# A change to a kernel

A Trainium2 kernel in raw Bass. Each change is traced through the code before it is run; then its result is given, and at the end why.

## The inputs

From the reference program:

~~~python
D_MODEL = 1024
BATCH = 1
SEQ = 256
DEPTH = 2
GRID_W = 64
CTX_LEN = 256
Q_BLOCK = 128
ROPE_BASE = 10000.0
EPS = 1e-6
MLA_HEADS = 8
MLA_NOPE = 64
MLA_ROPE = 32
MLA_QK = MLA_NOPE + MLA_ROPE
MLA_V = 64
MLA_Q_RANK = 384
MLA_KV_RANK = 256
GQA_HEADS = 8
GQA_KV_HEADS = 2
GQA_GROUP = GQA_HEADS // GQA_KV_HEADS
GQA_DIM = 64
FOUR_GROUPS = 4
FOUR_GROUP_DIM = 128
FOUR_WIDTH = FOUR_GROUPS * FOUR_GROUP_DIM
D_FF = 2816
CONV_W = 3
N_BRANCH = 3
KV_COLS = MLA_KV_RANK + MLA_ROPE + 2 * GQA_KV_HEADS * GQA_DIM
Q_COLS = MLA_Q_RANK + GQA_HEADS * GQA_DIM
FOUR_START = KV_COLS + Q_COLS
GATE_START = FOUR_START + FOUR_WIDTH
IN_COLS = GATE_START + N_BRANCH * D_MODEL
A_HEADS = 8
A_HEAD_DIM = 64
A_WIDTH = A_HEADS * A_HEAD_DIM
DILATED_PATTERNS = ((128, 1), (512, 4), (2048, 16))
A_HALF_STEPS = 64
A_BLOCK = 64
REL_BUCKETS = 32
REL_MAX_DISTANCE = 1024
B_HEADS = 4
B_KEY_DIM = 128
B_VAL_DIM = 256
B_K_WIDTH = B_HEADS * B_KEY_DIM
B_V_WIDTH = B_HEADS * B_VAL_DIM
CHUNK = 32
def setup_inputs(seed=0):
    out = dict(first_inputs(seed))
    for name, value in second_inputs(seed + 1).items():
        if name != "x":
            out[name + "_2"] = value
    return out
def setup_inputs(seed=0):
    import zlib
    import numpy as np
    out = dict(_drawn_inputs(seed))
    spreads = {}
    factors = {'ctx': 2.968,
     'b_mod': 3.808,
     'g_norm1': 8.0,
     'g_norm2': 6.056,
     'g_cq': 8.0,
     'g_ckv': 8.0,
     'g_qn_mla': 8.0,
     'g_kn_mla': 8.0,
     'g_qn_gqa': 8.0,
     'g_kn_gqa': 8.0,
     'conv_b': 8.0,
     'gla_gate_up_2': 2.674,
     'gla_gate_bias_2': 7.741,
     'gla_norm_2': 28.764,
     'hgrn_lower_bounds_2': 8.0,
     'hgrn_norm_2': 25.542,
     'rel_bias_2': 8.0}
    for name, (base, spread) in spreads.items():
        noise = np.random.default_rng([zlib.crc32(name.encode()), seed]).standard_normal(out[name].shape)
        drawn = base * np.exp(spread * noise) if base else spread * noise
        out[name] = __import__('jax').numpy.asarray(drawn.astype(out[name].dtype))
    for name, factor in factors.items():
        out[name] = (out[name] * factor).astype(out[name].dtype)
    return out
~~~

## The kernel

This version passes the check below. Parts that the changes do not touch are left out, as marked.

~~~python
from contextlib import ExitStack
import concourse.bass as bass
import numpy as np
from concourse import mybir
F32 = mybir.dt.float32
F32R = mybir.dt.float32r
U32 = mybir.dt.uint32
ALU = mybir.AluOpType
ACT = mybir.ActivationFunctionType
AX = mybir.AxisListType
P = 128
D = 1024
KD = D // P
SEQ = 256
# ... lines 15 to 17 left out
HEADS = 8
# ... lines 19 to 22 left out
AT_CQ, AT_QG, AT_FOUR, AT_GATE = 544, 928, 1440, 1952
# ... lines 24 to 26 left out
KF = D_FF // P
# ... lines 28 to 46 left out
DIFFS = 2 * SEQ - 1
BUCKETS = 32
MASKED = -1e30
RING = 2
PAIRS = 2
MERGE_ROWS = 18
SLOT = MERGE_ROWS * P
COLS = 256
CHUNK8 = KD * COLS
# ... lines 56 to 58 left out
GEMM_BANKS = 4
# ... lines 60 to 64 left out
FIRST_MOD = 2 * D // COLS
MOD_CHUNKS = MOD // COLS
MOD_STRIPS = 4
MOD_ROWS = 32 * (MOD_STRIPS - 1) + 2
MOD_FILLS = [16 * t + i for t in range(4) for i in (1, 3, 6, 8, 11, 13)]
FIRST_LOADS, OTHER_LOADS = 3, 35
X_UPDATES = 48
class Units:
    def __init__(self):
        self.turn, self.made, self.reads = 0, 0, [0] * GEMM_BANKS
# ... lines 75 to 80 left out
    def event(self):
        self.made += 1
        return self.made_now()
    def made_now(self):
        return self.made if self.loop is None else self.loop[0] * self.loop[1] + self.made
    def reads_now(self, b, back=0):
        n = self.reads[b] - back
        return n if self.loop is None or not self.loop[2][b] else self.loop[0] * self.loop[2][b] + n
# ... lines 89 to 93 left out
    def leave(self, times):
        _, events, per, made, reads = self.loop
        assert self.made - made == events and [a - b for a, b in zip(self.reads, reads)] == per
        self.made = made + times * events
        self.reads = [r + times * p for r, p in zip(reads, per)]
        self.loop = None
class Tally:
    def __init__(self, sem):
        self.sem, self.n, self.loop = sem, 0, None
    def next(self, by=1):
        self.n += by
        return self.now()
# ... lines 106 to 110 left out
    def leave(self, times):
        _, per, n = self.loop
        assert self.n - n == per, (self.n - n, per)
        self.n, self.loop = n + times * per, None
class Ring:
    def __init__(self, sems):
        self.n, self.landed = 0, [Tally(s) for s in sems]
    def next(self, loads=1):
        s = self.n % RING
        self.n += 1
        return s, self.landed[s].next(16 * loads)
# ... lines 122 to 138 left out
def two_block_kernel(nc, a, out):
    ctx = ExitStack()
    with ctx:
        def sb(name, shape, dt=F32):
            return ctx.enter_context(nc.sbuf_tensor(name, shape, dt))
        def sem(name):
            return ctx.enter_context(nc.semaphore(name))
        pb = [ctx.enter_context(nc.psum_tensor(f"bank{i}", [P, 512], F32)) for i in range(8)]
        x_tok = sb("x_tok", [P, 4, D])
# ... lines 148 to 155 left out
        mod_gain = sb("mod_gain", [P, DEPTH, 2, KD, 2])
        eps = sb("eps", [P, 4])
        small = sb("small", [P, 96])
        lbv = sb("lbv", [P, 3, C_HEADS])
        SIZES = (RING * SLOT, 2 * PAIRS * SLOT, 2 * KD * 512, 24576)
        RAW, SPLIT, ACTS, X = (sum(SIZES[:i]) for i in range(4))
# ... lines 162 to 173 left out
        def view(at, *shape):
            return shaped(rows(P, at, int(np.prod(shape))), shape)
# ... lines 176 to 181 left out
        raw_w = view(RAW, RING, SLOT)
        w_co, w_fi = parts("weights", SPLIT, PAIRS, SLOT)
        hT = parts("normed", ACTS, KD, 512)
        squares = view(X, 4 * D)
        xn = view(X + 4096, 2, D)
        affine = view(X + 6144, 2, KD, P)
# ... lines 188 to 193 stand in the diff
        diff_sb = rows(HEADS, X + 21136, DIFFS)
        kT = view(SPLIT, 9, 512)
        latq = view(SPLIT + 5120, 3, 512)
        w_uq_sb = view(SPLIT + 6656, 3, 768)
        o_both = rounded("branch_out", X, 4, 2, KD * P).rearrange("p t s (k n) -> p t s k n", k=KD)
        oT = [o_both[:, :, s] for s in range(2)]
# ... lines 200 to 202 left out
        proj = view(X + 8192, 4, AT_GATE)
# ... lines 204 to 241 left out
        biasH = view(X + 6144, 2, HEADS, SEQ)
# ... lines 243 to 246 left out
        oa = view(X + 14848, 2, 512)
        ya = view(X + 17408, 4, P)
        c_in = [view(X + 17920 + i * 3072, 6, 512) for i in range(2)]
        C_Q, C_K, C_G, C_V = 0, 1, 3, 5
        gate_dram = nc.dram_tensor("gate_rows", [2 * DEPTH, 2 * KD, P], F32, kind="Internal").ap()
        diff_dram = nc.dram_tensor("bias_by_distance", [HEADS, DIFFS], F32, kind="Internal").ap()
# ... lines 253 to 258 stand in the diff
        dve_done, act_done = sem("dve_done"), sem("act_done")
        banks_cleared = sem("banks_cleared")
        silu_ready, diff_ready, diff_saved = sem("silu_ready"), sem("diff_ready"), sem("diff_saved")
        mid_ready, mid_coarse = sem("mid_ready"), sem("mid_coarse")
        mod_ready, gates_saved, gates_loaded = sem("mod_ready"), sem("gates_saved"), sem("gates_loaded")
        x_done = sem("x_done")
        roots_ready, xn_ready = sem("roots_ready"), sem("xn_ready")
        h_coarse, h_ready, act_coarse = sem("h_coarse"), sem("h_ready"), sem("act_coarse")
        ukv_loaded, uq_loaded, dft_loaded = sem("ukv_loaded"), sem("uq_loaded"), sem("dft_loaded")
        raw_ready, sq_ready, ssh_ready = sem("raw_ready"), sem("sq_ready"), sem("ssh_ready")
        rsh_ready, nrm_ready = sem("rsh_ready"), sem("nrm_ready")
        scores_done, max_done, exp_done = sem("scores_done"), sem("max_done"), sem("exp_done")
        pT_done, pT_copied, biased = sem("pT_done"), sem("pT_copied"), sem("biased")
        conv_mid, silu_done, m_done = sem("conv_mid"), sem("silu_done"), sem("m_done")
        bias_loaded, up_cleared, up_loaded = sem("bias_loaded"), sem("up_cleared"), sem("up_loaded")
        tri_loaded, ln_loaded, ln_root = sem("tri_loaded"), sem("ln_loaded"), sem("ln_root")
        abs_ready, lng_ready, gate_ready = sem("abs_ready"), sem("lng_ready"), sem("gate_ready")
        d_ready, exps_ready = sem("d_ready"), sem("exps_ready")
        qe_ready, kd_ready, qd_ready = sem("qe_ready"), sem("kd_ready"), sem("qd_ready")
        span2_ready, span3_ready, crossed = sem("span2_ready"), sem("span3_ready"), sem("crossed")
        scan_read, o_sq, y_ready = sem("scan_read"), sem("o_sq"), sem("y_ready")
        f_ready, lb_ready, lb_diff = sem("f_ready"), sem("lb_ready"), sem("lb_diff")
        out_saved = sem("out_saved")
        def kview(w):
            return w.rearrange("(k p) n -> p k n", p=P)
# ... lines 284 to 289 left out
        def _(pe):
            u = Units()
            ring = Ring(landed)
            fine = Tally(fine_ready)
# ... lines 294 to 296 left out
            def weights(loads=1):
                s, v = ring.next(loads)
                pe.wait_ge(landed[s], v)
                return raw_w[:, s, :]
            def release():
                slot_release.append(("mm", u.made))
            def split_weights(k, n, loads=1):
                ring.next(loads)
                p = fine.n % PAIRS
                pe.wait_ge(fine_ready, fine.next())
                slot_release.append(("fine", fine.n))
                return [w[:, p, 0:k * n].rearrange("p (k n) -> p k n", k=k) for w in (w_co, w_fi)]
            def begin():
                b = u.bank()
                if u.loop is not None or u.reads[b] > 1:
                    pe.wait_ge(bank_read[b], u.reads_now(b, 1))
# ... lines 313 to 316 left out
            def evacuated(reads=None):
                for b in range(GEMM_BANKS):
                    if u.reads[b]:
                        pe.wait_ge(bank_read[b], u.reads_now(b) if reads is None else reads[b])
            def seen_next(s, by=1):
                pe.wait_ge(s, seen[s].next(by))
# ... lines 323 to 334 left out
            def transposes(ins, parts_in=P, width=P):
                ps = begin()
                for j, blk in enumerate(ins):
                    w = blk.shape[1]
                    mm = nc.tensor.transpose(ps[0:w, j * width:j * width + parts_in], blk, ident[0:parts_in, 0:parts_in])
                end(mm)
# ... lines 341 to 351 left out
            def token_rows(o, acts, a0, t, w, k_rows, n, first, last):
                for k in range(k_rows):
                    mm = three(o, [v[:, a0 + k, t * P:(t + 1) * P] for v in acts], [v[:, k, 0:n] for v in w],
                               first and k == 0, last and k == k_rows - 1)
                return mm
            def token_product(acts, t, w, n):
                ps = begin()
                end(token_rows(ps[:, 0:n], acts, 0, t, w, KD, n, True, True))
            def latent_product(acts, t, w, k_rows, n, c0):
                ps = begin()
                for k in range(k_rows):
# ... lines 363 to 377 stand in the diff
                    pe.wait_ge(bank_read[mod_copied[-1][0]], mod_copied[-1][1])
                    transposes([mod_row[:, m * P:(m + 1) * P] for m in range(2)], parts_in=MOD_ROWS)
                if not last:
# ... lines 381 to 391 stand in the diff
                        seen_next(h_ready)
                        token_product(hT, t - 1, w, COLS)
                if project:
                    seen_next(h_ready)
                    token_product(hT, nt - 1, w, COLS)
                else:
                    pe.wait_ge(h_ready, seen[h_ready].next(nt))
            def project(l):
                full = items_of(l)
                for c in range(COLS, AT_GATE, COLS):
                    n = min(COLS, AT_GATE - c)
# ... lines 403 to 407 left out
                projected.append(u.made)
# ... lines 409 to 505 left out
            def fourier(l):
# ... lines 507 to 509 left out
                for j in range(times + 1):
# ... lines 511 to 519 left out
                    if j >= 1:
                        b, n = copied[j - 1]
                        pe.wait_ge(bank_read[b], n)
# ... lines 523 to 527 left out
            def merge(l):
# ... lines 529 to 537 left out
                with pe.Fori(0, KD // 2) as i:
                    enter_loop(i, 12, 14, [3, 4, 3, 4], True)
                    for _ in range(2):
                        first = split_weights(MERGE_ROWS, P, 3)
                        for b in range(2):
                            gate([(first, 8 * b + k) for k in range(KD)])
                        second = split_weights(MERGE_ROWS, P, 4)
# ... lines 545 to 567 left out
            def ffn_up(l):
                n = items_of(l) * P
                def pair():
# ... lines 571 to 581 left out
            def ffn_down(l):
                nt = items_of(l)
                made = seen[m_done].n
                with pe.Fori(0, D // COLS) as i:
                    enter_loop(i, nt, 3 + nt, [1] * 4, True)
                    k0, accs = 0, []
                    for part, rows in enumerate(DOWN_ROWS):
                        w = split_weights(rows, COLS)
                        pe.wait_ge(m_done, made + k0 + rows)
                        for t in range(nt):
                            if part == 0:
                                accs.append(begin())
# ... lines 594 to 596 left out
                        if part < 3:
                            end(mm)
                        k0 += rows
                    leave_loop(D // COLS)
                seen[m_done].next(KF)
            pe.wait_ge(first_loaded, 16 * FIRST_LOADS)
# ... lines 603 to 620 stand in the diff
                attend(l)
                if l == 0:
                    mod_chunk(last=True)
                    gate_transposes()
                fourier(l)
                merge(l)
                mix_out(l)
                norm(items_of(l))
                ffn_up(l)
                ffn_down(l)
            def turn_x(*updates):
                for t in range(2):
                    pe.wait_ge(x_done, updates[t])
                    for half in range(2):
                        transposes([x_tok[:, t, k * P:(k + 1) * P] for k in range(4 * half, 4 * half + 4)])
                evacuated()
# ... lines 637 to 774 left out
        def _(act):
            u = Units()
            ring = Ring(landed)
# ... lines 778 to 785 left out
            act.dma_start(x_tok[:, 0:2, :], a["x"][0].rearrange("(t p) d -> p t d", p=P)).then_inc(x_loaded, 16)
            act.dma_start(x_tok[:, 2:4, :], a["ctx"][0].rearrange("(t p) d -> p t d", p=P)).then_inc(x_loaded, 16)
            def take():
                b = u.bank()
                act.wait_ge(gemm_done, u.event())
                return b, pb[b]
            def skip(n=1):
                for _ in range(n):
                    u.bank()
                    u.event()
            def read(ins, b):
                ins.then_inc(bank_read[b], 1)
# ... lines 798 to 800 left out
            def settle():
                act.wait_ge(act_done, done.now())
            def evacuated():
                for b in range(GEMM_BANKS):
                    if u.reads[b]:
                        act.wait_ge(bank_read[b], u.reads_now(b))
            def seen_next(s, by=1):
                act.wait_ge(s, seen[s].next(by))
# ... lines 809 to 832 left out
            def squares_of_x(nt, updates=None):
                for t in range(nt):
                    if updates:
                        act.wait_ge(x_done, updates - nt + t + 1)
                    step(nc.scalar.activation(squares[:, t * D:(t + 1) * D], x_tok[:, t, :], ACT.Square, accum_out=small[:, t:t + 1]))
            def norm(l, second, nt, updates):
                if updates:
                    sqrt_table()
                    squares_of_x(nt, updates)
                settle()
                nc.scalar.activation(small[:, 4:4 + nt], small[:, 0:nt], ACT.Sqrt, scale=1.0 / D,
                                     bias=eps[:, 0:1]).then_inc(roots_ready, 1)
                if l == second == 0:
                    split(CHUNK8)
                act.wait_ge(mod_ready, 1 if l == second == 0 else 2)
                before = seen[h_ready].n
                for t in range(nt):
                    if t >= 2:
                        act.wait_ge(h_ready, before + t - 1)
                    b, ps = take()
                    for k in range(4):
                        m = nc.scalar.activation(affine[:, t % 2, k, :], ps[:, k * P:(k + 1) * P], ACT.Identity,
                                                 scale=mod_gain[:, l, second, k, t // 2:t // 2 + 1],
                                                 bias=mod_t[:, l, 3 * KD * second + k, t // 2:t // 2 + 1])
                        if k < 3:
                            step(m)
                    read(m, b)
                    act.wait_ge(bank_read[b], u.reads_now(b))
# ... lines 861 to 866 stand in the diff
                        if t >= 1:
                            copy_out(proj[:, t - 1, 0:COLS], n=COLS)
                if not second:
                    copy_out(proj[:, nt - 1, 0:COLS], n=COLS)
                seen[h_ready].next(nt)
            def project(l):
                full = items_of(l)
                for c in range(COLS, AT_GATE, COLS):
                    n = min(COLS, AT_GATE - c)
                    if c + COLS < AT_GATE:
                        split(KD * min(COLS, AT_GATE - c - COLS))
                    for t in range(4):
# ... lines 879 to 881 left out
                        elif m > 0:
                            skip()
# ... lines 884 to 968 left out
            def heads_loop(heads, p_sb, pT_sb, keys_of, s_in, fill, fills, after):
                made = []
                for i in range(heads + 2):
                    if i < heads:
# ... lines 973 to 978 left out
                        nc.scalar.activation(p_sb[:, J % 2, 0:nk], src, ACT.Exp, bias=small[:, 48 + J % 4:49 + J % 4],
                                             accum_out=small[:, 52 + J % 4:53 + J % 4]).then_inc(exp_done, 1)
                    if i >= 2:
# ... lines 982 to 984 left out
                        if i >= 4:
                            act.wait_ge(gemm_done, made[i - 4])
# ... lines 987 to 1002 left out
            def merge(l):
                n = items_of(l) * P
                act.wait_ge(gates_saved, 16)
                with act.Fori(0, KD // 2) as i:
# ... lines 1007 to 1009 left out
                    for f in range(2):
                        split(SLOT, 4)
                        for br in range(3):
# ... lines 1013 to 1017 left out
                            act.wait_ge(bank_read[b1], u.reads_now(b1))
# ... lines 1019 to 1026 left out
            def ffn_up(l):
# ... lines 1028 to 1035 left out
                def pair(f, used):
                    split(CHUNK8)
                    act.wait_ge(mid_ready, used)
                    taps = [middle(conv_a, j, f + j) for j in range(2)]
                    split(CHUNK8)
                    for j, (b, v) in enumerate(taps):
                        act.wait_ge(bank_read[b], v)
# ... lines 1043 to 1057 left out
            def ffn_down(l):
                nt = items_of(l)
                with act.Fori(0, D // COLS) as i:
                    u.enter(i, nt, 3 + nt)
                    ring.enter(i, [1] * 4)
                    coarse.enter(i, 4)
                    for part in range(4):
                        split(AFTER_DOWN[part])
                        if part < 3:
                            u.event()
                    skip(nt)
                    for c in (u, ring, coarse):
                        c.leave(D // COLS)
            seen[mid_ready].next()
            copy_out(cols[:, C_SHEET, 0:2 * KD], n=2 * KD)
            evacuated()
            nc.scalar.activation(sil_c[:, :, :], cols[:, C_SHEET, 0:2 * KD].rearrange("p (s k) -> p k s", s=2),
# ... lines 1075 to 1085 stand in the diff
                project(l)
                act.wait_ge(diff_saved, 16)
                latents(l)
                heads_prep(l)
                attend(l)
                if l == 0:
                    mod_chunk(last=True)
                    skip()
                split(SLOT, 3)
# ... lines 1095 to 1098 left out
                norm(l, 1, items_of(l), updates)
# ... lines 1100 to 1122 left out
            def exponentials(d, unit):
# ... lines 1124 to 1127 left out
                nc.scalar.activation(inv, mid, ACT.Exp, scale=-unit).then_inc(exps_ready, 1)
                nc.scalar.activation(last, last, ACT.Exp, scale=unit).then_inc(exps_ready, 1)
                nc.scalar.activation(spans[d], spans[d], ACT.Exp, scale=unit).then_inc(exps_ready, 1)
                act.wait_ge(exps_ready, n + 1)
                nc.scalar.activation(mid, mid, ACT.Exp, scale=unit).then_inc(exps_ready, 1)
                act.wait_ge(exps_ready, n + 3)
                nc.scalar.activation(run, run, ACT.Exp, scale=unit).then_inc(exps_ready, 1)
# ... lines 1135 to 1258 left out
        def _(dve):
# ... lines 1260 to 1262 left out
            slots = [0]
# ... lines 1264 to 1266 left out
            def take():
                b = u.bank()
                dve.wait_ge(gemm_done, u.event())
                return b, pb[b]
            def skip(n=1):
                for _ in range(n):
                    u.bank()
                    u.event()
            def read(ins, b):
                ins.then_inc(bank_read[b], 1)
# ... lines 1277 to 1279 left out
            def settle():
                dve.wait_ge(dve_done, done.now())
# ... lines 1282 to 1284 left out
            def evacuated():
                for b in range(GEMM_BANKS):
                    if u.reads[b]:
                        dve.wait_ge(bank_read[b], u.reads_now(b))
            def seen_next(s, by=1):
                dve.wait_ge(s, seen[s].next(by))
            def copy_out(dst, m=P, n=512):
                b, ps = take()
                read(nc.vector.tensor_copy(dst, ps[0:m, 0:n]), b)
            def fine(size):
                s, p = slots[0] % RING, coarse.n % PAIRS
                slots[0] += 1
                dve.wait_ge(coarse_ready, coarse.next())
                nc.vector.tensor_tensor(w_fi[:, p, 0:size], raw_w[:, s, 0:size], w_co[:, p, 0:size].bitcast(F32),
                                        ALU.subtract).then_inc(fine_ready, 1)
            def fine_of(acts, k0, k, t0, t):
                b, ps = take()
                seen_next(act_coarse)
                read(nc.vector.tensor_tensor(acts[1][:, k0:k0 + k, t0:t0 + t],
                                             ps[:, 0:k * t].rearrange("p (k t) -> p k t", k=k),
                                             acts[0][:, k0:k0 + k, t0:t0 + t].bitcast(F32), ALU.subtract), b)
            def split_here(parts, src):
                link(nc.vector.tensor_copy(parts[0], src))
# ... lines 1308 to 1314 stand in the diff
            def mod_out(unit, l, c, n):
                b, ps = made(unit)
                at = slice(2 * c, 2 * (c + n))
                bias = cols[:, 5, l * MOD_TILES + 2 * c:l * MOD_TILES + 2 * (c + n)]
                bias = bias.rearrange("p (m s) -> p m s", s=1).to_broadcast([P, 2 * n, 2])
                strips = ps[:, 0:2 * n * P].rearrange("p (m j r) -> p m r j", m=2 * n, j=MOD_STRIPS)[:, :, 0:2, :]
                link(nc.vector.tensor_reduce(mod_t[:, l, at, :], strips, AX.X, ALU.add))
                read(nc.vector.tensor_tensor(mod_t[:, l, at, :], mod_t[:, l, at, :], bias, ALU.add), b)
            filled, noted = [FIRST_MOD], [FIRST_MOD]
            def mod_units(last=False):
                units = [later()] if noted[0] > FIRST_MOD else []
                noted[0] += 1
                return units if last else units + [later()]
            def mod_chunk(units=None, last=False):
                units = units or mod_units(last)
                if filled[0] > FIRST_MOD:
                    mod_out(units[0], *divmod(filled[0] - 1, MOD_CHUNKS), 1)
                if not last:
                    slots[0] += 1
                    filled[0] += 1
                    b, ps = made(units[-1])
                    read(nc.vector.tensor_copy(mod_row, ps[0:MOD_ROWS, 0:COLS]), b)
            def gains(l, second):
                sec, g = (4, T_G2) if second else (1, T_G1)
# ... lines 1339 to 1365 stand in the diff
                    m = nc.vector.tensor_scalar(affine[:, t % 2, k, :], ps[:, (k - 4) * P:(k - 3) * P],
                                                mod_gain[:, l, second, k, t // 2:t // 2 + 1],
                                                mod_t[:, l, 3 * KD * second + k, t // 2:t // 2 + 1], ALU.mult, ALU.add)
# ... lines 1369 to 1375 stand in the diff
                seen_next(h_coarse)
                nc.vector.tensor_tensor(hT[1][:, :, at], affine[:, t % 2, :, :], hT[0][:, :, at].bitcast(F32),
                                        ALU.subtract).then_inc(h_ready, 1)
            def project(l):
                full = items_of(l)
                for c in range(COLS, AT_GATE, COLS):
                    n = min(COLS, AT_GATE - c)
                    if c + COLS < AT_GATE:
                        fine(KD * min(COLS, AT_GATE - c - COLS))
                    for t in range(4):
# ... lines 1386 to 1388 left out
                        elif m > 0:
                            skip()
            def latents(l):
# ... lines 1392 to 1396 left out
                used = []
# ... lines 1398 to 1408 left out
                for t in range(4):
                    if t >= 2:
                        dve.wait_ge(gemm_done, used[t - 2])
# ... lines 1412 to 1417 left out
                    m.then_inc(xn_ready, 1)
# ... lines 1419 to 1425 left out
            def heads_prep(l):
                tiles = prep_tiles(l)
                def sums_of(which, kind):
                    heads, d = (GQA_HEADS_OF[kind], GQA_DIM) if which else (HEADS, MLA_QK)
                    seen_next(sq_ready)
                    nc.vector.tensor_reduce(small[:, 8 * which:8 * which + heads],
                                            nrm[which][:, 0:heads * d].rearrange("p (h d) -> p h d", h=heads),
                                            AX.X, ALU.add).then_inc(ssh_ready, 1)
                def finish(which, kind, t):
# ... lines 1435 to 1452 left out
                    if t < 2:
                        link(m)
                        half = rope.shape[3]
# ... lines 1456 to 1477 left out
                for s, (kind, t) in enumerate(tiles):
# ... lines 1479 to 1485 left out
                    chunks = [mod_units()] if l == 0 else []
# ... lines 1487 to 1508 left out
            def heads_loop(heads, keys_of, dst, bias, fill, fills, after):
                for i in range(heads + 3):
                    if i < heads:
# ... lines 1512 to 1515 left out
                        if bias is not None:
                            if i >= 2:
                                dve.wait_ge(exp_done, J - 2)
                            nc.vector.scalar_tensor_tensor(out=s_sb[:, J % 2, :], in0=src, scalar=A_DIM ** -0.5, in1=bias(i),
                                                           op0=ALU.mult, op1=ALU.add).then_inc(biased, 1)
# ... lines 1521 to 1542 left out
            def merge(l):
                n = items_of(l) * P
                with dve.Fori(0, KD // 2) as i:
# ... lines 1546 to 1548 left out
                    for f in range(2):
# ... lines 1550 to 1558 left out
                        for br in range(3):
                            b, ps = take()
                            dve.wait_ge(bank_read[sigmoids[br][0]], sigmoids[br][1])
                            dst = tmp[:, br - 1, 0:n] if br else y
                            read(nc.vector.tensor_tensor(dst, sg[:, br, 0:n], ps[:, 0:n], ALU.mult), b)
                            dve.wait_ge(bank_read[b], u.reads_now(b))
# ... lines 1565 to 1571 left out
            def add_to_x(use, t, c, s, b, ps, k):
                gates, pieces = gate_b[use], piece[use]
                read(nc.vector.tensor_tensor(pieces[:, k % 2, :], ps[:, 0:COLS], gates[:, s, bass.ds(c, COLS)], ALU.mult), b)
                dve.wait_ge(bank_read[b], u.reads_now(b))
                xs = x_tok[:, t, bass.ds(c, COLS)]
                nc.vector.tensor_tensor(xs, xs, pieces[:, k % 2, :], ALU.add).then_inc(x_done, 1)
# ... lines 1578 to 1586 left out
            def ffn_up(l):
# ... lines 1588 to 1601 left out
                def pair(f):
# ... lines 1603 to 1606 left out
                    for j in range(2):
                        b = taps(f + j + KF, conv_v, j)
                        dve.wait_ge(bank_read[b], u.reads_now(b))
                        seen_next(silu_done)
                        nc.vector.tensor_tensor(mT[:, bass.ds(f + j, 1), 0:n], conv_a[:, j, 0:n], conv_v[:, j, 0:n],
                                                ALU.mult).then_inc(mid_ready, 1)
# ... lines 1613 to 1626 left out
            def ffn_down(l):
                nt = items_of(l)
                with dve.Fori(0, D // COLS) as i:
                    u.enter(i, nt, 3 + nt)
                    coarse.enter(i, 4)
                    for part in range(4):
                        fine(AFTER_DOWN[part])
                        if part < 3:
                            u.event()
                    dve.wait_ge(gates_loaded, 16 * GATE_LOADS[2 * l + 1])
                    for t in range(nt):
                        b, ps = take()
                        add_to_x(1, t, i * COLS, t // 2, b, ps, t)
                    for c in (u, coarse):
                        c.leave(D // COLS)
                n_x[0] += (D // COLS - 1) * nt
                slots[0] += 4 * (D // COLS - 1)
            for b in range(GEMM_BANKS):
                nc.vector.memset(pb[b][:, 0:COLS], 0.0).then_inc(banks_cleared, 1)
            for j, e in enumerate((EPS, MLA_QK * EPS, GQA_DIM * EPS, LN_EPS)):
# ... lines 1647 to 1669 stand in the diff
                    dve.wait_ge(diff_saved, 16)
                heads_prep(l)
                attend(l)
                if l == 0:
                    mod_chunk(last=True)
                    copy_out(gate_rows, 2 * KD)
                    evacuated()
                    for layer, second in ((0, 1), (1, 0)):
                        step(gains(layer, second))
                    gains(1, 1).then_inc(mod_ready, 1)
                fine(SLOT)
# ... lines 1681 to 1684 left out
                norm(l, 1, items_of(l))
# ... lines 1686 to 1701 left out
            def decays(d, g):
# ... lines 1703 to 1722 left out
                nc.vector.tensor_tensor(far[:, :, 0:8:7], far[:, :, 1:7:5], total[:, :, 1:7:5], ALU.add).then_inc(d_ready, 1)
            def factors(d, scan, q, k):
                run, mid, last, inv, span2, _ = decay[d]
                dve.wait_ge(exps_ready, 5 * scan + 4)
                step(nc.vector.tensor_tensor(mid, mid, q, ALU.mult))
                nc.vector.tensor_tensor(inv, inv, k, ALU.mult).then_inc(qe_ready, 1)
# ... lines 1729 to 1738 left out
            def scan_scores(d):
                b, ps = take()
                if masked:
                    dve.wait_ge(bank_read[masked[-1][0]], masked[-1][1])
# ... lines 1743 to 1750 left out
            def scan_norm(V, f0, gain0, gates, root):
                nv = V // P
                units = GROUP * nv
                dve.wait_ge(bank_read[root[0]], root[1])
# ... lines 1755 to 1767 left out
            def mixer_out(following):
                for c in range(D // COLS):
# ... lines 1770 to 1781 left out
                    if c % 2 == 1:
                        evacuated()
                        for t in range(2):
                            at, half = 16 + 12 * t + 6 * (c // 2), slice((c - 1) * COLS, (c + 1) * COLS)
                            step(nc.vector.bn_stats(small[:, at:at + 6], x_tok[:, t, half]))
            def layer_norm(l):
                settle()
                dve.wait_ge(ln_loaded, 32 * (l + 1))
                for t in range(2):
                    nc.vector.bn_aggr(small[:, 72 + 2 * t:74 + 2 * t], small[:, 16 + 12 * t:28 + 12 * t]).then_inc(ln_root, 1)
# ... lines 1792 to 1797 left out
                    nc.vector.tensor_tensor(xs, xs, lnb[:, 1, :], ALU.add).then_inc(x_done, 1)
# ... lines 1799 to 1814 left out
            def turned_out(i):
# ... lines 1816 to 1820 left out
                dve.wait_ge(bank_read[b], u.reads_now(b))
# ... lines 1822 to 1864 left out
            def forget(g):
                c = c_in[g % 2]
                evacuated()
                for d in range(2):
# ... lines 1869 to 1873 left out
                    nc.vector.tensor_scalar(c[:, C_K + d, :], c[:, C_G + d, :], -1.0, 1.0, ALU.mult, ALU.add).then_inc(f_ready, 1)
# ... lines 1875 to 1918 left out
        def _(pool):
            loads = [0]
            def load(dst, src):
                pool.dma_start(dst, src).then_inc(loaded, 16)
# ... lines 1923 to 1951 left out
            for l in range(DEPTH):
                if l:
                    pool.wait_ge(x_done, updates)
                else:
                    pool.wait_ge(diff_ready, 1)
                    pool.dma_start(diff_dram, diff_sb).then_inc(diff_saved, 16)
                pool.dma_start(w_ukv_sb, kview(a["w_ukv"][l])).then_inc(ukv_loaded, 16)
                pool.wait_ge(gemm_done, projected[l])
                pool.dma_start(w_uq_sb, kview(a["w_uq"][l])).then_inc(uq_loaded, 16)
# ... lines 1961 to 1963 left out
                if l == 0:
                    pool.wait_ge(mod_ready, 2)
# ... lines 1966 to 1976 left out
                made = KF * l
# ... lines 1978 to 1981 left out
                def fine(f):
                    nc.gpsimd.tensor_tensor(mid(mT_parts[1], f), mid(mT, f), mid(mT_parts[0], f).bitcast(F32),
                                            ALU.subtract).then_inc(m_done, 1)
                pool.wait_ge(mid_ready, made + 2)
                coarse(0)
                with pool.Fori(0, KF - 1) as i:
                    pool.wait_ge(mid_coarse, i + (made + 1))
                    pool.wait_ge(mid_ready, i + (made + 3))
                    coarse(i + 1)
                    fine(i)
                pool.wait_ge(mid_coarse, made + KF)
# ... lines 1993 to 2009 left out
            def scan(d, q, k):
                run, _, last, _, _, span3 = decay[d]
                pool.wait_ge(exps_ready, 5 * n_scans[0] + 2)
                nc.gpsimd.tensor_tensor(last, last, k, ALU.mult).then_inc(kd_ready, 1)
                pool.wait_ge(exps_ready, 5 * n_scans[0] + 5)
                nc.gpsimd.tensor_tensor(run, run, q, ALU.mult).then_inc(qd_ready, 1)
                n_scans[0] += 1
                far = spans[d][:, 1, :].rearrange("p (h c) -> p h c", h=GROUP)
                for src, t in ((last, d), (run, 1 - d)):
                    pool.wait_ge(kd_ready if src is last else qd_ready, n_scans[0])
# ... lines 2020 to 2032 left out
            for t in range(2):
                pool.wait_ge(x_done, updates + 3 + t)
                pool.dma_start(out[0, t * P:(t + 1) * P, :], x_tok[:, t, :]).then_inc(out_saved, 16)
            pool.wait_ge(out_saved, 32)
        @block.sync
        def _(sp):
            n = [0]
            kinds = {"mm": gemm_done, "fine": fine_ready}
            def load(pieces):
                if n[0] >= RING:
                    kind, v = slot_release[n[0] - RING]
                    sp.wait_ge(kinds[kind], v)
                fill(n[0] % RING, pieces)
                n[0] += 1
            def fill(s, pieces):
                at = 0
                for src in pieces:
                    k, w = src.shape[1], src.shape[2]
                    sp.dma_start(raw_w[:, s, at:at + k * w].rearrange("p (k n) -> p k n", k=k), src).then_inc(landed[s], 16)
                    at += k * w
            def stream(times, slots, pieces_of):
                first = n[0]
                for j in range(slots):
                    load(pieces_of(0, j))
                per = slot_release[first + slots][1] - slot_release[first][1]
                with sp.Fori(1, times) as i:
                    for j in range(slots):
                        kind, v = slot_release[first + slots + j - RING]
                        sp.wait_ge(kinds[kind], i * per + (v - per))
                        fill((first + j) % RING, pieces_of(i, j))
                n[0] += slots * (times - 1)
            def chunks(w, start, end):
# ... lines 2065 to 2076 stand in the diff
                        chunks(w_mod[later], 0, MOD)
                def merge_pieces(i, j):
                    c = i * (2 * P) + (j // 2) * P
                    gate = [w_in[:, :, bass.ds(c + (AT_GATE + b * D), P)] for b in range(3)]
                    if j % 2 == 0:
                        return [gate[0], gate[1], gate[2][:, 0:2, :]]
# ... lines 2083 to 2085 left out
                chunks(w_o, COLS, D)
# ... lines 2087 to 2111 left out
def constants():
# ... lines 2113 to 2115 left out
    norm = 1.0 / np.sqrt(SEQ * P)
# ... lines 2117 to 2126 left out
    half, exact = BUCKETS // 2, BUCKETS // 4
# ... lines 2128 to 2163 left out
~~~

## The check

Each version is built for the chip and then run in the instruction-level simulator with its race detector on. The run must end, and the outputs must be finite and agree with the reference within bounds. A version can fail by a data race, a semaphore race, a deadlock, NaN or inf, wrong values, a read of memory that it has not written, or a refusal by the build. The simulator fills memory that was never written with NaN and refuses most reads of bytes that still belong to an earlier tile. The race detector takes semaphore waits and drains, with what follows from them, as order. Queue order serves between TensorE's matmuls and transposes, except in the row-tile case below; on another engine it does not order a compute instruction's write after an earlier compute instruction's read, whatever the distance. It also counts as data races, when nothing orders them, two engines on one PSUM bank and 32-partition quadrant, reads included; two matmuls from different row tiles of one tiling mode into one bank and quadrant; and two Pool instructions in which different Q7 cores both read or both write the same 16 partitions, the cores being counted from each operand's start partition. A wait on an engine's compute instruction covers its earlier compute instructions. Most reads of SBUF or PSUM bytes last written under another tensor's name are refused, padding included.

## Change 1, to the kernel above

~~~diff
--- before.py
+++ after.py
@@ -188,6 +188,8 @@
         sheets = view(X + 16000, len(SHEET_ROWS), P)
         first_rows = rows(MOD_ROWS, X + 8192, 2 * D)
         mod_row = rows(MOD_ROWS, X + 24192, COLS)
+        first_w = [view(at, CHUNK8) for at in [RAW + s * SLOT for s in range(RING)] + [SPLIT + s * SLOT for s in range(2 * PAIRS)]
+                   + [ACTS + s * CHUNK8 for s in range(FIRST_MOD - RING - 2 * PAIRS)]]
         onehot_sb = rows(BUCKETS, X + 20096, DIFFS)
         rel_sb = rows(BUCKETS, X + 20608, HEADS)
         lncount_sb = rows(HEADS, X + 20624, DIFFS)
@@ -253,6 +255,7 @@
         first_loaded = sem("first_loaded")
         x_loaded, loaded = sem("x_loaded"), sem("loaded")
         landed = [sem(f"weights_landed{i}") for i in range(RING)]
+        first_landed = [sem(f"first_landed{i}") for i in range(RING, FIRST_MOD)]
         coarse_ready, fine_ready = sem("coarse_ready"), sem("fine_ready")
         gemm_done = sem("gemm_done")
         bank_read = [sem(f"bank_read{i}") for i in range(GEMM_BANKS)]
@@ -363,15 +366,34 @@
                     mm = nc.tensor.matmul(ps[:, 0:n], acts[:, k, t * P:(t + 1) * P], w[:, k, c0:c0 + n],
                                           start=(k == 0), stop=(k == k_rows - 1))
                 end(mm)
-            def mod_product():
-                w = weights()[:, 0:CHUNK8].rearrange("p (k n) -> p k n", k=KD)
+            def mod_product(w=None):
+                own = w is None
+                w = (weights()[:, 0:CHUNK8] if own else w).rearrange("p (k n) -> p k n", k=KD)
                 ps = begin()
                 for k in range(KD):
                     strip = 32 * (k % MOD_STRIPS)
                     mm = nc.tensor.matmul(ps[strip:strip + 2, 0:COLS], sil_c[:, k, :], w[:, k, :],
                                           start=(k < MOD_STRIPS), stop=(k >= KD - MOD_STRIPS))
                 end(mm)
-                release()
+                if own:
+                    release()
+            def first_product(c):
+                if c < RING:
+                    mod_product()
+                else:
+                    pe.wait_ge(first_landed[c - RING], 16)
+                    mod_product(first_w[c])
+                b = (u.turn - 1) % GEMM_BANKS
+                first_copied.append((b, u.reads[b]))
+            def first_transposes(pair):
+                for b, n in first_copied[2 * pair:2 * pair + 2]:
+                    pe.wait_ge(bank_read[b], n)
+                transposes([first_rows[:, m * P:(m + 1) * P] for m in range(4 * pair, 4 * pair + 4)], parts_in=MOD_ROWS)
+            def xn_transposes(t):
+                seen_next(xn_ready)
+                for half in range(2):
+                    transposes([xn[:, t % 2, k * P:(k + 1) * P] for k in range(4 * half, 4 * half + 4)])
+            first_copied = []
             mod_copied = []
             def mod_chunk(last=False):
                 if mod_copied:
@@ -381,11 +403,10 @@
                     mod_product()
                     b = (u.turn - 1) % GEMM_BANKS
                     mod_copied.append((b, u.reads[b]))
-            def norm(nt, project=False):
+            def norm(nt, project=False, started=0):
                 for t in range(nt):
-                    seen_next(xn_ready)
-                    for half in range(2):
-                        transposes([xn[:, t % 2, k * P:(k + 1) * P] for k in range(4 * half, 4 * half + 4)])
+                    if t >= started:
+                        xn_transposes(t)
                     if project and t == 1:
                         w = split_weights(KD, COLS)
                     if project and t >= 1:
@@ -603,18 +624,23 @@
             pe.wait_ge(banks_cleared, GEMM_BANKS)
             transposes([sheets[0:2 * KD, C_SHEET, :]], parts_in=2 * KD)
             pe.wait_ge(silu_ready, 1)
-            for _ in range(FIRST_MOD):
-                mod_product()
+            for c in range(5):
+                first_product(c)
             pe.wait_ge(loaded, 16 * OTHER_LOADS)
             for s in range(C_SHEET):
                 transposes([sheets[0:SHEET_ROWS[s], s, :]], parts_in=SHEET_ROWS[s])
-            evacuated()
-            for c in range(FIRST_MOD // 2):
-                transposes([first_rows[:, m * P:(m + 1) * P] for m in range(4 * c, 4 * c + 4)], parts_in=MOD_ROWS)
             ps = begin()
             end(nc.tensor.matmul(ps[0:HEADS, 0:DIFFS], rel_sb, onehot_sb, start=True, stop=True))
+            first_transposes(0)
+            first_transposes(1)
+            first_product(5)
+            first_product(6)
+            first_transposes(2)
+            xn_transposes(0)
+            first_product(7)
+            first_transposes(3)
             for l in range(DEPTH):
-                norm(4, project=True)
+                norm(4, project=True, started=int(l == 0))
                 project(l)
                 latents(l)
                 heads_prep(l)
@@ -861,6 +887,8 @@
                     settle()
                     nc.scalar.copy(hT[0][:, 0:4, t * P:(t + 1) * P], affine[:, t % 2, 0:4, :]).then_inc(h_coarse, 1)
                     skip()
+                    if t == l == second == 0:
+                        skip(2)
                     if not second:
                         if t == nt - 1:
                             split(CHUNK8)
@@ -1075,11 +1103,11 @@
                                  ACT.Silu).then_inc(silu_ready, 1)
             act.wait_ge(x_loaded, 32)
             squares_of_x(4)
-            skip(FIRST_MOD)
-            [ring.next() for _ in range(FIRST_MOD)]
+            skip(5)
+            [ring.next() for _ in range(RING)]
             for s in range(C_SHEET):
                 copy_out(cols[:, s, 0:SHEET_ROWS[s]], n=SHEET_ROWS[s])
-            skip(FIRST_MOD // 2 + 1)
+            skip(6)
             updates = 0
             for l in range(DEPTH):
                 norm(l, 0, 4, updates)
@@ -1308,7 +1336,7 @@
                 return nc.vector.tensor_tensor(parts[1], src, parts[0].bitcast(F32), ALU.subtract)
             def later():
                 b = u.bank()
-                return b, u.event()
+                return b, u.event(), u.reads_now(b)
             def made(unit):
                 dve.wait_ge(gemm_done, unit[1])
                 return unit[0], pb[unit[0]]
@@ -1339,27 +1367,33 @@
                 gain = cols[:, 2 * l, g:g + KD].rearrange("p (k s) -> p k s", s=1).to_broadcast([P, KD, 2])
                 return nc.vector.scalar_tensor_tensor(out=mod_gain[:, l, second, :, :], in0=mod_t[:, l, sec * KD:(sec + 1) * KD, :],
                                                       scalar=1.0, in1=gain, op0=ALU.add, op1=ALU.mult)
-            def norm(l, second, nt):
+            def xn_of(t):
+                nc.vector.tensor_scalar(xn[:, t % 2, :], x_tok[:, t, :], small[:, 8 + t:9 + t], None, ALU.mult).then_inc(xn_ready, 1)
+            def norm_begin(nt):
                 seen_next(roots_ready)
                 link(nc.vector.reciprocal(small[:, 8:8 + nt], small[:, 4:4 + nt]))
+            def norm(l, second, nt, first=None):
                 used = []
+                if first is None:
+                    norm_begin(nt)
                 for t in range(nt):
                     if t >= 2:
                         dve.wait_ge(gemm_done, used[t - 2])
-                    nc.vector.tensor_scalar(xn[:, t % 2, :], x_tok[:, t, :], small[:, 8 + t:9 + t], None,
-                                            ALU.mult).then_inc(xn_ready, 1)
-                    if t == 0 and l == second == 0:
-                        fine(CHUNK8)
+                    if t >= 2 or first is None:
+                        xn_of(t)
                     if t >= 1:
-                        norm_out(l, t - 1, second, used)
+                        norm_out(l, t - 1, second, used, first if t == 1 else None)
                 norm_out(l, nt - 1, second, used)
                 if not second:
                     fine(CHUNK8)
                     skip()
-            def norm_out(l, t, second, used):
-                skip()
-                b, ps = take()
-                used.append(u.made)
+            def norm_out(l, t, second, used, unit=None):
+                if unit is None:
+                    skip()
+                    unit = later()
+                b, ps = made(unit)
+                reads = unit[2]
+                used.append(unit[1])
                 if t >= 1 and not second:
                     skip()
                 for k in range(4, 8):
@@ -1369,7 +1403,7 @@
                     if k < 7:
                         step(m)
                 read(m, b)
-                dve.wait_ge(bank_read[b], u.reads_now(b))
+                dve.wait_ge(bank_read[b], reads)
                 settle()
                 at = slice(t * P, (t + 1) * P)
                 link(nc.vector.tensor_copy(hT[0][:, 4:8, at], affine[:, t % 2, 4:8, :]))
@@ -1647,23 +1681,38 @@
                 step(nc.vector.memset(eps[:, j:j + 1], e))
             nc.vector.memset(small[:, 95:96], 0.0).then_inc(mid_ready, 1)
             skip()
-            for c in range(FIRST_MOD):
-                slots[0] += 1
+            def first_row(c):
+                if c < RING:
+                    slots[0] += 1
                 copy_out(first_rows[:, c * COLS:(c + 1) * COLS], MOD_ROWS, COLS)
+            for c in range(5):
+                first_row(c)
             skip(C_SHEET)
             evacuated()
-            for c in range(0, FIRST_MOD, 2):
-                mod_out(later(), 0, c, 2)
-            evacuated()
+            dve.wait_ge(loaded, 16 * OTHER_LOADS)
+            b, ps = take()
+            read(nc.vector.tensor_tensor(diff_sb, ps[0:HEADS, 0:DIFFS], lncount_sb, ALU.add), b)
+            dve.wait_ge(bank_read[b], u.reads_now(b))
+            nc.vector.memset(small[:, 95:96], 0.0).then_inc(diff_ready, 1)
+            mod_out(later(), 0, 0, 2)
+            mod_out(later(), 0, 2, 2)
+            first_row(5)
+            first_row(6)
+            mod_out(later(), 0, 4, 2)
+            dve.wait_ge(x_loaded, 32)
+            norm_begin(4)
+            xn_of(0)
+            fine(CHUNK8)
+            xn_of(1)
+            skip()
+            first_unit = later()
+            first_row(7)
+            mod_out(later(), 0, 6, 2)
+            settle()
+            dve.wait_ge(bank_read[(u.turn - 1) % GEMM_BANKS], u.reads_now((u.turn - 1) % GEMM_BANKS))
             gains(0, 0).then_inc(mod_ready, 1)
-            b, ps = take()
-            read(nc.vector.tensor_copy(diff_sb, ps[0:HEADS, 0:DIFFS]), b)
-            dve.wait_ge(bank_read[b], u.reads_now(b))
-            dve.wait_ge(loaded, 16 * OTHER_LOADS)
-            nc.vector.tensor_tensor(diff_sb, diff_sb, lncount_sb, ALU.add).then_inc(diff_ready, 1)
-            dve.wait_ge(x_loaded, 32)
             for l in range(DEPTH):
-                norm(l, 0, 4)
+                norm(l, 0, 4, None if l else first_unit)
                 project(l)
                 latents(l)
                 if l == 0:
@@ -2065,12 +2114,17 @@
                 for c in range(start, end, COLS):
                     load([w[:, :, c:min(c + COLS, end)]])
             w_mod = [kview(a["w_mod"][l]) for l in range(DEPTH)]
-            chunks(w_mod[0], 0, FIRST_MOD * COLS)
+            chunks(w_mod[0], 0, RING * COLS)
+            for c in range(RING, FIRST_MOD):
+                if c == FIRST_MOD - 1:
+                    chunks(kview(a["w_in"][0]), 0, COLS)
+                sp.dma_start(first_w[c].rearrange("p (k n) -> p k n", k=KD),
+                             w_mod[0][:, :, c * COLS:(c + 1) * COLS]).then_inc(first_landed[c - RING], 16)
             for l in range(DEPTH):
                 w_in = kview(a["w_in"][l])
                 w_br = [kview(a[w][l]) for w in ("w_br_mla", "w_br_gqa", "w_four")]
                 w_o, w_up, w_down = kview(a["w_o"][l]), kview(a["w_up"][l]), kview(a["w_down"][l])
-                chunks(w_in, 0, AT_GATE)
+                chunks(w_in, COLS if l == 0 else 0, AT_GATE)
                 if l == 0:
                     chunks(w_mod[0], FIRST_MOD * COLS, MOD)
                     for later in range(1, DEPTH):
~~~

### Trace

1. Hunks, in order.
 - `first_w`: eight CHUNK8 views over RAW, SPLIT and ACTS.
 - `first_landed`: six new semaphores, for chunks 2..7.
 - PE: `mod_product(w)`, `first_product`, `first_transposes`, `xn_transposes`, `first_copied`.
 - PE `norm(..., started)` and a reordered preamble: products 0-4, sheets, bias matmul, transposes 0 and 1, products 5 and 6, transposes 2, xn 0, product 7, transposes 3.
 - ACT: `skip(2)` inside norm, `skip(5)`, two ring steps, `skip(6)`.
 - DVE: `later()` also returns a read count. `xn_of` and `norm_begin` are split out, and `norm_out` takes a unit.
 - DVE preamble: same order as PE. `diff_sb` is formed by one add, and `gains(0, 0)` now stands last.
 - SP: two ring chunks, direct loads 2..7, with the first `w_in` chunk placed before load 7.

2. Space. SLOT = 18*128 = 2304 and CHUNK8 = 2048, so RAW = 0, SPLIT = 4608, ACTS = 13824, X = 22016. FIRST_MOD = 8. `first_w[2..5]` sit at SPLIT + 0, 1, 2 and 3 slots; `first_w[6]` and `[7]` sit at ACTS + 0 and + 2048. Each view fits its area. PE waits `first_landed[c - RING] >= 16` before each read, so the bytes are written first, under the view's own name.

3. Can a weight split overwrite a chunk still in use? ACT's first `split(CHUNK8)` writes pair 0 in SPLIT. Before it, ACT copied the sheets, and `take()` waited for sheet transposes that PE issues after product 4. Chunks 2, 3 and 4 are finished by then. Pair 0 cannot touch the fourth slot (chunk 5) under either a grouped or an interleaved layout: its fine part is slot 1 or slot 2. The split of pair 1 comes at t = 3, after gemm waits that cover product 5. That closes it.

4. Can `hT` overwrite chunks 6 and 7? ACT's first write of `hT` comes after `act.wait_ge(mod_ready, 1)`. That increment follows `mod_out(later(), 0, 6, 2)`, whose gemm wait covers product 7. The same wait protects `first_rows` (X+8192) from the copies into `proj`.

5. Ring counts. ACT takes two ring steps, so its next split expects slot 0 at 32. SP loads chunks 0 and 1, then `w_in` as n = 2 into slot 0, making 32. SP waits for `slot_release[0]`, the event of product 0. DVE's `slots` is 2, slot 0 as well. `w_in` has 8 chunks up to column 1952: one early, seven from COLS. The counts match.

6. Units, with S sheets, numbering turns from 0. PE: cols 0; products 1..5; sheets 6..5+S; bias 6+S; transposes 7+S and 8+S; products 9+S and 10+S; transposes 11+S; xn halves 12+S and 13+S; product 14+S; transposes 15+S.
 ACT: copies cols, skips 5, copies S, skips 6 (6+S..11+S), takes 12+S, skips 13+S, then skips 2.
 DVE: skips cols, copies five, skips S, takes 6+S, uses 7+S and 8+S, copies 9+S and 10+S, uses 11+S, skips 12+S, reserves 13+S as `first_unit`, copies 14+S, uses 15+S. All three agree.

7. Deadlock? PE's xn half 1 reuses the bank of 9+S, product 7 that of 10+S, and transposes 3 that of 11+S; DVE reads all of those before its `fine(CHUNK8)`. That `fine` needs ACT's split, which needs product 0 and a DMA only. Then `first_row(7)` and `mod_out` lead to `mod_ready`, and ACT frees 12+S for PE's turn 16+S. DVE frees 13+S in `norm_out`. No cycle appears.

8. `first_transposes` waits for `first_copied[2*pair:2*pair+2]`; pair 3 gets products 6 and 7, columns 1536..2047. Rows outside the strips hold finite old bank contents, and the reduction picks only rows 0:2 of each 32, so no wrong value enters.

9. `diff_sb`: one PSUM and one SBUF input is legal on VectorE. The wait for `bank_read[b]` stands before the `memset` that raises `diff_ready`, so Pool's DMA is ordered. That wait also covers the earlier memset of `small[:, 95:96]`.

10. xn: `x_loaded >= 32` and `norm_begin`'s `link` precede `xn_of(0)`. ACT's Sqrt does not need `mod_ready`. At t = 2 `used[0]` is `first_unit`'s event, so xn slot 0 is free. The read count saved in `first_unit` stays right, because turns 14+S and 15+S use other banks.

11. Inputs of `gains(0, 0)`: `settle()` and the wait on bank (u.turn-1)%4 cover the last add into `mod_t`; `evacuated()` covers `cols`. Its reads are ordered.

12. Who orders the output of `gains(0, 0)` for its DVE reader? The removed lines after it were a `take()`, a `tensor_copy` with `read`, and `dve.wait_ge(bank_read[b], u.reads_now(b))`. That wait, on a later DVE instruction, covered `gains`. `norm` then also began with a linked reciprocal. Both now stand before `gains`.

13. The new sequence by hand. `gains(0, 0).then_inc(mod_ready, 1)` writes `mod_gain[:, 0, 0, :, :]`. Then comes `norm(0, 0, 4, first_unit)`: `first` is not None, so `norm_begin` is passed over. At t = 0 all three conditions are false. At t = 1 no `xn_of` runs, and `norm_out(0, 0, 0, used, first_unit)` is called. `made(unit)` emits only `dve.wait_ge(gemm_done, unit[1])`, the event of xn half 1, which PE reaches without `gains`. `t >= 1` is false inside. Next, k = 4 issues `tensor_scalar(affine[:, 0, 4, :], ..., mod_gain[:, 0, 0, 4, 0:1], mod_t[...])`.

14. Does anything between them wait on DVE's own progress? `settle()` in `norm_out` stands after the four reads. DVE does not wait on `mod_ready`; only ACT does there. The `step(m)` results are awaited later still. So write and read of `mod_gain` are adjacent on VectorE with no wait. The Trainium skill's VectorE page states that the DRAIN does not make a same-engine read-after-write safe, and that a just-written per-partition scalar operand is read stale without a semaphore. Queue order is not order for the detector here.

15. Remaining place: `later()` now returns three values. The printed users index the tuple or pass it to `made`; users in lines left out cannot be checked.

16. Forecast: bank, ring and unit counts hold and no cycle is found. The unordered access is the first `norm_out` reading `mod_gain` right after `gains(0, 0)`. It is present on every schedule and early in the run, so a data race is expected to be reported first.

Verdict before the run: it fails with a data race (chance of passing: 5 in 100).

### Result

The version failed with a data race.

~~~text
RaceCondition: Single-core race (core 0)
READ(mod_gain) without proper synchronization with prior op WRITE(mod_gain) which is DVE instruction #32, but this READ is only synchronized with DVE instructions through #31.
Prior Instruction I-13031 : DVE TensorScalarPtr wait:S[bank_read1]>=6 out=[dt.float32@mod_gain_set:[[64, 128], [1, 16]]] in=[dt.float32@mod_t_set+16:[[192, 128], [1, 16]], 1, dt.float32@cols_set+88:[[763, 128], [1, 8], [0, 2]]] op0=AluOpType.add reverse0=False op1=AluOpType.mult reverse1=False apply_transpose=False is_tensor_scalar_addr=False is_scalar_tensor_tensor=True is_tensor_tensor_scan=False negate_second_output=False  update:S[mod_ready]++1
Current Instruction I-13033 : DVE TensorScalarPtr wait:S[gemm_done]>=20 out=[dt.float32@region3_set+6656:[[24576, 128], [1, 128]]] in=[dt.float32@bank3_set:[[512, 128], [1, 128]], dt.float32@mod_gain_set+8:[[64, 128], [1, 1]], dt.float32@mod_t_set+8:[[192, 128], [1, 1]]] op0=AluOpType.mult reverse0=False op1=AluOpType.add reverse1=False apply_transpose=False is_tensor_scalar_addr=False is_scalar_tensor_tensor=False is_tensor_tensor_scan=False negate_second_output=False  update:S[dve_done]++1
~~~

## Trying a fix

Step 14 found it. DVE instruction #32, I-13031, is `gains(0, 0)`, which writes `mod_gain` and increments `mod_ready`. I-13033 is the k = 4 `tensor_scalar` of `norm_out`, waiting only for `gemm_done` >= 20, so DVE is synchronized through #31. A wait on `mod_ready` must precede `norm`.

~~~diff
--- before.py
+++ after.py
@@ -1712,4 +1712,5 @@
             dve.wait_ge(bank_read[(u.turn - 1) % GEMM_BANKS], u.reads_now((u.turn - 1) % GEMM_BANKS))
             gains(0, 0).then_inc(mod_ready, 1)
+            dve.wait_ge(mod_ready, 1)
             for l in range(DEPTH):
                 norm(l, 0, 4, None if l else first_unit)
~~~

The wait counts the increment attached to `gains(0, 0)`, so all four scalar reads follow its write. The next printed increment of `mod_ready`, on `gains(1, 1)`, is later on VectorE and ordered after this wait. No unit, ring or bank count moves, and `gains` needs nothing that follows it, so no cycle arises. The remaining risk is a second fault that the early stop hid, likely in a left-out user of `later()`. Chance of passing: 85 in 100.

The patched version passed the check.

The run confirms that the wait on `mod_ready` cures the fault: the write of `mod_gain` is complete before `norm_out` reads it. It adds one wait on VectorE's own increment and gives up no part of the change; `norm_begin`, `xn_of(0)` and `xn_of(1)` still stand ahead of `gains(0, 0)`. The try's "must precede `norm`" is stricter than needed: the wait could also stand inside `norm`, ahead of the first `tensor_scalar` that reads `mod_gain`. The patched version was not run on a chip.

## Why change 1 failed

The deciding rule is in the Trainium skill's VectorE page: the DRAIN does not make a same-engine read-after-write safe. There, a per-partition scalar operand taken from the op just before was measured stale on trn2 with no semaphore between. The chip is exposed to the same stale read of gains.

Before the change, the `bank_read` wait on the later `tensor_copy` into `diff_sb` covered `gains`.

The trace in hindsight. The forecast was right. Steps 12 to 14 decided it, by listing the waits removed after `gains` and then the next DVE reader. Step 12's list leaves out the removed add into `diff_sb` and the removed waits on `loaded` and `x_loaded`; none of them orders `gains`.

Step 7 is false in "which needs product 0 and a DMA only". ACT's first split also stands behind its sheet copies, as step 3 had used. Event 14+S is printed as 20, so S = 6, and the last sheet event is 12. PE reaches it, and event 18, which `split` itself waits for, without that split, so no cycle follows.

Step 3 rests on the layout made by `parts`, and step 12 partly on `link`; both are left out. Step 15 left unseen users of `later()` open. The pass of the patched version, which differs only by the wait, settles that doubt, and those of steps 3 to 11, for the simulator.

To carry over. When lines that followed a VectorE write are moved or removed, list the waits that stood after that write. Then check that its next VectorE reader, above all one taking it as a per-partition scalar, is still ordered after the write: by a drain, or by a wait on a semaphore that the write or a later VectorE compute instruction raises, directly or through waits on other engines.
